# A change to a kernel

A Trainium2 kernel in raw Bass. Each change is traced through the code before it is run; then its result is given, and at the end why.

## The inputs

From the reference program:

~~~python
D_MODEL = 1024
BATCH = 1
SEQ = 512
DEPTH = 1
CHUNK = 64
MIX_WIDTH = D_MODEL
GM_WIDTH = MIX_WIDTH // 2
GM_BLOCK = 128
GM_GROUPS = 4
GM_CH = GM_WIDTH // GM_GROUPS
MLA_HEADS = 8
QK_NOPE = 64
QK_ROPE = 32
QK_DIM = QK_NOPE + QK_ROPE
V_DIM = 64
MLA_WIDTH = MLA_HEADS * V_DIM
Q_LORA = 384
KV_LORA = 256
ROPE_THETA = 10000.0
Q_BLOCK = 128
IN_COLS = 2 * GM_WIDTH + Q_LORA + KV_LORA + QK_ROPE
N_EXPERTS = 64
TOP_K = 8
N_GROUPS = 8
TOPK_GROUPS = 4
EXPERT_FF = 256
SHARED_FF = 256
ROUTED_SCALE = 2.5
EXPERT_BLOCK = 8
EPS = 1e-6
kernel_name = "hybrid_gmlp_mla_moe_adaln_trunk"
_drawn_inputs = setup_inputs
def setup_inputs(seed: int = 0) -> dict:
    key = jax.random.key(seed)
    ks = jax.random.split(key, 32)
    L, D = DEPTH, D_MODEL
    def nrm(k, shape, scale):
        return jax.random.normal(k, shape, dtype=jnp.float32) * scale
    def gain(k, shape):
        return 1.0 + 0.02 * jax.random.normal(k, shape, dtype=jnp.float32)
    offset = jax.random.randint(ks[2], (BATCH, 1), 0, 256, dtype=jnp.int32) * CHUNK
    positions = offset + jnp.arange(SEQ, dtype=jnp.int32)[None, :]
    return {
        "x": nrm(ks[0], (BATCH, SEQ, D), 1.0),
        "c": nrm(ks[1], (BATCH, D), 1.0),
        "positions": positions,
        "norm_mix_g": gain(ks[3], (L, D)),
        "norm_ffn_g": gain(ks[4], (L, D)),
        "w_ada": nrm(ks[5], (L, D, 6 * D), 0.5 * D ** -0.5),
        "b_ada": nrm(ks[6], (L, 6 * D), 0.02),
        "w_in": nrm(ks[7], (L, D, IN_COLS), D ** -0.5),
        "gm_ln_g": gain(ks[8], (L, GM_GROUPS, GM_CH)),
        "gm_ln_b": nrm(ks[9], (L, GM_GROUPS, GM_CH), 0.02),
        "gm_ws": nrm(ks[10], (L, GM_GROUPS, GM_BLOCK, GM_BLOCK), GM_BLOCK ** -0.5),
        "gm_bs": gain(ks[11], (L, GM_GROUPS, GM_BLOCK)),
        "q_a_g": gain(ks[12], (L, Q_LORA)),
        "w_q_up": nrm(ks[13], (L, Q_LORA, MLA_HEADS * QK_DIM), Q_LORA ** -0.5),
        "kv_a_g": gain(ks[14], (L, KV_LORA)),
        "w_kv_up": nrm(ks[15], (L, KV_LORA, MLA_HEADS * (QK_NOPE + V_DIM)), KV_LORA ** -0.5),
        "q_norm_g": gain(ks[16], (L, QK_DIM)),
        "k_norm_g": gain(ks[17], (L, QK_DIM)),
        "out_norm_g": gain(ks[18], (L, MIX_WIDTH)),
        "w_out": nrm(ks[19], (L, MIX_WIDTH, D), MIX_WIDTH ** -0.5),
        "w_router": nrm(ks[20], (L, D, N_EXPERTS), D ** -0.5),
        "router_bias": nrm(ks[21], (L, N_EXPERTS), 0.01),
        "w_exp_gate": nrm(ks[22], (L, N_EXPERTS, D, EXPERT_FF), D ** -0.5),
        "w_exp_up": nrm(ks[23], (L, N_EXPERTS, D, EXPERT_FF), D ** -0.5),
        "w_exp_down": nrm(ks[24], (L, N_EXPERTS, EXPERT_FF, D), EXPERT_FF ** -0.5),
        "w_sh_gate": nrm(ks[25], (L, D, SHARED_FF), D ** -0.5),
        "w_sh_up": nrm(ks[26], (L, D, SHARED_FF), D ** -0.5),
        "w_sh_down": nrm(ks[27], (L, SHARED_FF, D), SHARED_FF ** -0.5),
    }
def setup_inputs(seed=0):
    import zlib
    import numpy as np
    out = dict(_drawn_inputs(seed))
    spreads = {}
    factors = {'norm_mix_g': 4.232,
     'gm_ln_g': 27.906,
     'gm_ln_b': 32.392,
     'gm_bs': 23.117,
     'q_a_g': 8.0,
     'kv_a_g': 4.703,
     'q_norm_g': 5.923,
     'k_norm_g': 8.0,
     'out_norm_g': 3.948,
     'norm_ffn_g': 2.926}
    for name, (base, spread) in spreads.items():
        noise = np.random.default_rng([zlib.crc32(name.encode()), seed]).standard_normal(out[name].shape)
        drawn = base * np.exp(spread * noise) if base else spread * noise
        out[name] = __import__('jax').numpy.asarray(drawn.astype(out[name].dtype))
    for name, factor in factors.items():
        out[name] = (out[name] * factor).astype(out[name].dtype)
    return out
~~~

## The kernel

This version passes the check below. Parts that the changes do not touch are left out, as marked.

~~~python
from contextlib import ExitStack
import numpy as np
import concourse.bass as bass
from concourse import mybir
F32 = mybir.dt.float32
F32R = mybir.dt.float32r
I32 = mybir.dt.int32
ALU = mybir.AluOpType
ACT = mybir.ActivationFunctionType
AX = mybir.AxisListType
P = 128
KB = 1024
# ... lines 13 to 25 left out
def trunk_kernel(nc, a, out):
    S, D = a["x"].shape[1:]
    T = S // P
    C = D // P
    GW = a["gm_ln_g"].shape[1] * a["gm_ln_g"].shape[2]
    GG, GB = a["gm_ws"].shape[1:3]
    QL, KL = a["q_a_g"].shape[1], a["kv_a_g"].shape[1]
    QC, KC = QL // P, KL // P
    QD = a["q_norm_g"].shape[1]
    H = a["w_q_up"].shape[2] // QD
    KVD = a["w_kv_up"].shape[2] // H
    VD = (D - GW) // H
    NOPE = KVD - VD
    ROPE = QD - NOPE
    RH = ROPE // 2
    IN = a["w_in"].shape[2]
    LAT = IN - 2 * GW
    NE, _, FF = a["w_exp_gate"].shape[1:]
    FC = FF // P
    EG = NE // N_GROUPS
    BANK = 512
    ADA = a["w_ada"].shape[2] // BANK
    ADA_FIRST = 4
    HK = C // 2
    MAXX = 32
    NSMALL = 9
    scale = float(QD) ** -0.5
# ... lines 53 to 55 left out
    with ExitStack() as ctx:
# ... lines 57 to 59 left out
        def at(name, kb, shape, dt=F32):
            return nc.alloc_sbuf_tensor_at(name, shape, dt, offset=base + int(kb * KB))
        def sem(name):
            return ctx.enter_context(nc.semaphore(name))
        bank = [ctx.enter_context(nc.psum_tensor(f"bank{i}", [P, BANK], F32)) for i in range(8)]
        x = at("x_sb", 0, [P, T, D])
        mod = at("mod_rows", 16, [P, 6, D])
        GATE1, SH2, G2, GATE2 = 2, 3, 4, 5
        w_u = at("w_u_sb", 40, [P, C, GW])
        w_v = at("w_v_sb", 56, [P, C, GW])
        w_lat = at("w_lat_sb", 72, [P, C, LAT])
        ada_w = [at(f"ada_w{i}", kb, [P, C, BANK]) for i, kb in enumerate((94, 110, 40))]
        h = at("h_sb", 126, [P, T, D])
        hT = at("hT", 143, [P, C, S])
        first_w = [at(f"first_w{i}", kb, [P, HK, D]) for i, kb in enumerate((94, 110, 167, 40))]
# ... lines 75 to 89 stand in the diff
        w_q_high = at("w_q_high", 80, [P, QC, H * QD], F32R)
        w_q_low = at("w_q_low", 126, [P, QC, H * QD], F32R)
        w_kv_high = [at(f"w_kv_high{i}", kb, [P, H * KVD], F32R) for i, kb in enumerate((159, 89))]
        w_kv_low = at("w_kv_low", 135, [P, KC, H * KVD], F32R)
        latT_high = at("latT_high", 56, [P, QC + KC, S], F32R)
# ... lines 95 to 115 stand in the diff
        sco = at("sco", 151, [P, T, NE])
        bia = at("bia", 152, [P, T, NE])
# ... lines 118 to 135 left out
        HC = C // 2
# ... lines 137 to 164 left out
        def small(name, shape, dt=F32):
# ... lines 166 to 169 left out
        ident = small("ident", [P, P])
# ... lines 171 to 175 left out
        part = small("part", [P, 1])
        backward = small("backward", [P, T])
        epsc = small("epsc", [P, 1])
# ... lines 179 to 183 left out
        lnst = small("lnst", [P, T * GG, 6])
        lnmv = small("lnmv", [P, T * GG, 2])
        latss = small("latss", [P, T, 2])
        qkss = small("qkss", [P, 2, T, H])
        oss = small("oss", [P, T, 2])
        xeT_high.append(at("xeT_high1", place[0], [P, C, P], F32R))
        xeT_low.append(at("xeT_low1", place[0] + 4, [P, C, P], F32R))
        ln_g = small("ln_g", [P, GW])
        ln_b = small("ln_b", [P, GW])
        ws_raw = small("ws_raw", [P, GG, GB])
        lsq = at("lsq", 18, [P, QL])
        ws_low = small("ws_low", [P, GG, GB])
        bsT = small("bsT", [P, GG])
        qa_g = small("qa_g", [P, QC])
        kva_g = small("kva_g", [P, KC])
        qn_g = small("qn_g", [P, QD])
        kn_g = small("kn_g", [P, QD])
        on_g = small("on_g", [P, C])
# ... lines 202 to 206 left out
        cos = small("cos", [P, T, RH])
        sin = small("sin", [P, T, RH])
# ... lines 209 to 221 left out
        ld = {n: sem("ld_" + n) for n in ("x", "c", "pos", "gmix", "gffn", "small", "ws", "wlat", "wv", "wu", "wq", "wr", "wsh", "wsd")}
# ... lines 223 to 225 left out
        (consts, dve_step, pool_step, silu_c, rs_ok, col_ok, col_mm, ada_dve, acc_ok, ada_mm, mod_ok, gains_ok,
         ss_ok, std_ok, h_ok, hT_tr, hT_raw, hT_ok, wsT_tr, wsT_ok, proj_mm, proj_ok) = (sem(n) for n in (
            "consts", "dve_step", "pool_step", "silu_c", "rs_ok", "col_ok", "col_mm", "ada_dve", "acc_ok", "ada_mm",
            "mod_ok", "gains_ok", "ss_ok", "std_ok", "h_ok", "hT_tr", "hT_raw", "hT_ok", "wsT_tr", "wsT_ok", "proj_mm", "proj_ok"))
        (stats_ok, vstats_ok, vstd_ok, lstd_ok, lrstd_ok, latn_ok, latT_tr, latT_ok, v_ok, gate_mm, gate_ok, kpe_ok, up_mm, up_ok, sq_ok,
# ... lines 231 to 240 stand in the diff
            "flip_set", "key_ok", "key_tr", "found_ok", "found_tr", "foundT_ok", "flip_mm", "src_ok", "wts_ok", "st_add", "w_ok"))
        (sgu_mm, ssilu_ok, shw_ok, shT_tr, shT_ok, sd_mm, sh_ok) = (sem(n) for n in (
            "sgu_mm", "ssilu_ok", "shw_ok", "shT_tr", "shT_ok", "sd_mm", "sh_ok"))
        ld_gu = [[sem(f"ld_gu{half}_{i}") for i in range(2)] for half in range(2)]
# ... lines 245 to 248 left out
        (d_high_ok, d_low_ok, xe_high_ok, xe_low_ok, hwT_high_ok, hwT_low_ok, gu_mm0, st_y, bias_zero, wup_high_ok, wup_ok, latT_low_ok, wout_high_ok, wout_ok, mixT_high_ok, mixT_low_ok) = (sem(n) for n in (
            "d_high_ok", "d_low_ok", "xe_high_ok", "xe_low_ok", "hwT_high_ok", "hwT_low_ok", "gu_mm0", "st_y", "bias_zero", "wup_high_ok", "wup_ok", "latT_low_ok", "wout_high_ok", "wout_ok", "mixT_high_ok", "mixT_low_ok"))
# ... lines 251 to 272 left out
        apart_sem = {"sp": sem("sp_apart"), "pool": sem("pool_apart")}
# ... lines 274 to 296 left out
        x_dram = a["x"].rearrange("b (t p) d -> p (b t) d", p=P)
# ... lines 298 to 301 left out
        NL = len(lat_cuts)
        V0 = T * NL
        U0 = V0 + T
        NI = T * H
# ... lines 306 to 311 stand in the diff
            sp.dma_start(cT[:], a["c"].rearrange("b (p c) -> p (b c)", c=C)).then_inc(ld["c"], 16)
            w_in_v = a["w_in"][0].rearrange("(p c) n -> p c n", c=C)
            for n in range(ADA_FIRST):
                s, k0 = divmod(n, 2)
                src = w_ada_v[:, k0 * HK:(k0 + 1) * HK, s * D:(s + 1) * D]
# ... lines 317 to 325 left out
            for j in range(ADA_FIRST, ADA):
                i, _ = ada_buffer(j)
# ... lines 328 to 330 left out
                if j == ADA_FIRST + 2:
                    sp.dma_start(w_v[:], w_in_v[:, :, GW:2 * GW]).then_inc(ld["wv"], 16)
                if j == ADA_FIRST + 4:
                    sp.wait_ge(hT_tr, 2 * T)
                    sp.dma_start(w_q[:], a["w_q_up"][0].rearrange("(p c) n -> p c n", c=QC)).then_inc(ld["wq"], 16)
# ... lines 336 to 349 stand in the diff
            sp.wait_ge(out_mm, 2 * T)
            for dst, name in ((ws_g, "w_sh_gate"), (ws_u, "w_sh_up")):
                sp.dma_start(dst[:], a[name][0].rearrange("(p c) n -> p c n", c=C)).then_inc(ld["wsh"], 16)
            sp.wait_ge(h2_ok, T)
            sp.dma_start(h2_dram[(T - 1) * P:T * P, 0:D], h2[:, T - 1]).then_inc(st_h2, 16)
            sp.dma_start(ws_d[:], a["w_sh_down"][0].rearrange("(p c) n -> p c n", c=FC)).then_inc(ld["wsd"], 16)
            def load_gate_up(e, i, half):
                for m, w in enumerate(("w_exp_gate", "w_exp_up")):
                    src = a[w][0, bass.ds(e, 1)].rearrange("o (p c) n -> p (o c) n", c=C)[:, half * HC:(half + 1) * HC, :]
                    sp.dma_start(w_gu[half][i][:, m], src).then_inc(ld_gu[half][i], 16)
            def load_down(e, i):
                src = a["w_exp_down"][0, bass.ds(e, 1)].rearrange("o (p c) n -> p (o c) n", c=FC)
# ... lines 362 to 391 left out
        def _(pool):
# ... lines 393 to 409 left out
            pool.wait_ge(ld["ws"], 16)
            pool.affine_select(out=ws_low[:], in_=ws_raw[:], compare_op=ALU.is_ge, fill=0.0, base=0, pattern=[[0, GG], [-1, GB]], channel_multiplier=1).then_inc(consts, 1)
            for t in range(T):
                pool.wait_ge(proj_ok, (t + 1) * NL)
# ... lines 414 to 426 stand in the diff
            pool.wait_ge(selm_ok, 1)
            pool.affine_select(out=flip[:], in_=ones[:], compare_op=ALU.is_equal, fill=0.0, base=1 - P, pattern=[[1, P]], channel_multiplier=1).then_inc(flip_set, 1)
# ... lines 429 to 473 left out
        def _(pe):
            def three_passes(dst, xh, xl, wh, wl, start, stop):
                pe.matmul(dst, xh, wh, start=start, stop=False)
                pe.matmul(dst, xh, wl, start=False, stop=False)
                return pe.matmul(dst, xl, wh, start=False, stop=stop)
# ... lines 479 to 499 left out
            def projection(i, t, w, n0, n1):
                if i >= 4:
                    pe.wait_ge(proj_ok, i - 3)
                for c in range(C):
                    if i == 0:
                        pe.wait_ge(hT_ok, c + 1)
                    last = pe.matmul(bank[2 + i % 4][:, 0:n1 - n0], hT[:, c, t * P:(t + 1) * P], w[:, c, n0:n1], start=(c == 0), stop=(c == C - 1))
                last.then_inc(proj_mm, 1)
# ... lines 508 to 533 left out
            for c in range(QC + KC):
                for t in range(T):
                    src = lat[:, t, c:QL:QC] if c < QC else lat[:, t, QL + c - QC:QL + KL:KC]
# ... lines 537 to 543 left out
            for t in range(T):
                for m in range(4):
                    i = 4 * t + m
                    if i >= 8:
                        pe.wait_ge(up_ok, i - 7)
                    c0, cn, n0, n1 = (0, QC, m * HQ, (m + 1) * HQ) if m < 2 else (QC, KC, (m - 2) * HV, (m - 1) * HV)
                    tokens = slice(t * P, (t + 1) * P)
                    for c in range(cn):
# ... lines 552 to 583 stand in the diff
                pe.wait_ge(exp_ok, i + 1)
# ... lines 585 to 591 stand in the diff
                pe.wait_ge(pT_ok, i + 1)
                if hd == 0 and t >= 2:
                    pe.wait_ge(o_ok, t - 1)
# ... lines 595 to 629 stand in the diff
                for half in range(2):
                    i = 2 * t + half
                    if i >= 2:
                        pe.wait_ge(h2T_ok, i - 1)
                    for c4 in range(4):
# ... lines 635 to 640 stand in the diff
                    h2_transposes(t + 1)
                pe.wait_ge(h2T_ok, 2 * t + 2)
                for c in range(C):
                    last = pe.matmul(bank[6][:, t * NE:(t + 1) * NE], h2T[:, c, t * P:(t + 1) * P], w_r[:, c, :], start=(c == 0), stop=(c == C - 1))
# ... lines 645 to 775 left out
        def _(act):
# ... lines 777 to 810 left out
            def load_smalls():
                act.dma_start(ws_raw[:], a["gm_ws"].rearrange("l g t s -> t (l g) s")).then_inc(ld["ws"], 16)
                smalls = [
                    (ln_g[:], bcast(a["gm_ln_g"].rearrange("l g c -> l (g c)"), GW)),
                    (ln_b[:], bcast(a["gm_ln_b"].rearrange("l g c -> l (g c)"), GW)),
                    (bsT[:], a["gm_bs"].rearrange("l g t -> t (l g)")),
                    (qa_g[:], a["q_a_g"].rearrange("l (p c) -> p (l c)", c=QC)),
# ... lines 818 to 824 stand in the diff
                for dst, src in smalls:
                    act.dma_start(dst, src, allow_slow_non_contiguous=True).then_inc(ld["small"], 16)
            for t in range(T):
                for m, (n0, n1) in enumerate(lat_cuts):
# ... lines 829 to 848 left out
            def gelu(dst, i, t):
                act.wait_ge(proj_mm, i + 1)
                act.activation(dst[:, t, :], bank[2 + i % 4][:, 0:GW], ACT.Gelu).then_inc(proj_ok, 1)
# ... lines 852 to 854 left out
            for c in range(QC + KC):
                act.wait_ge(latT_tr, c + 1)
                gain = qa_g[:, c:c + 1] if c < QC else kva_g[:, c - QC:c - QC + 1]
                if c == 0:
                    act.wait_ge(ld["small"], 16 * NSMALL)
                    act.wait_ge(ada_dve, ADA)
# ... lines 861 to 866 stand in the diff
                for m in range(4):
                    i = 4 * t + m
                    act.wait_ge(up_mm, i + 1)
                    if m < 2:
                        act.copy(q[:, t, m * HH:(m + 1) * HH, :], bank[i % 8][:, 0:HH * QD].rearrange("p (h d) -> p h d", h=HH)).then_inc(up_ok, 1)
                    else:
# ... lines 873 to 895 stand in the diff
                if i >= NPB:
                    act.wait_ge(pT_tr, i - NPB + 1)
                act.activation(prob[i % NPB][:, 0:(t + 1) * P], bank[i % NSB][:, 0:(t + 1) * P], ACT.Exp, bias=nmax[:, t, hd:hd + 1],
                               accum_out=den[:, t, hd:hd + 1]).then_inc(exp_ok, 1)
            def prob_copy(i):
                t, hd = divmod(i, H)
# ... lines 902 to 922 stand in the diff
            for t in range(T - 1):
                std2(t)
# ... lines 925 to 1034 left out
        def _(dve):
            steps = [0]
            def link(ins):
                steps[0] += 1
                ins.then_inc(dve_step, 1)
                dve.wait_ge(dve_step, steps[0])
# ... lines 1041 to 1086 left out
            def ada_block(j):
# ... lines 1088 to 1094 left out
                for c in range(1, C):
                    ins = dve.scalar_tensor_tensor(acc[n % 3][:], w[:, c, :], cact[:, c:c + 1], acc[n % 3][:], ALU.mult, ALU.add)
# ... lines 1097 to 1110 left out
            for t in range(T):
                ada_block(ADA_FIRST + 1 + t)
                lat_sums(t)
                if t == 2:
                    dve.wait_ge(wsT_tr, 1)
                    dve.tensor_copy(ws_raw[:], bank[6][:].rearrange("p (g n) -> p g n", g=GG)).then_inc(wsT_ok, 1)
            dve.wait_ge(lstd_ok, 2)
            dve.reciprocal(latss[:], latss[:]).then_inc(lrstd_ok, 1)
            for j in range(ADA_FIRST + T + 1, ADA):
                ada_block(j)
# ... lines 1121 to 1178 stand in the diff
                dve.wait_ge(s_mm, i + 1)
                link(dve.memset(bank[i % NSB][0:CHUNK, t * P + CHUNK:(t + 1) * P], NEG))
                dve.tensor_reduce(nmax[:, t, hd:hd + 1], bank[i % NSB][:, 0:(t + 1) * P], AX.X, ALU.max, negate=True).then_inc(nmax_ok, 1)
            def outputs(t):
                dve.wait_ge(av_mm, (t + 1) * H)
# ... lines 1184 to 1229 stand in the diff
            dve.wait_ge(sco_ok, 1)
            dve.wait_ge(st_h2, 16 * T)
            dve.wait_ge(h2T_tr, 2 * T)
            link(dve.tensor_tensor(bia[:], sco[:], rbias[:].unsqueeze(1).to_broadcast([P, T, NE]), ALU.add))
# ... lines 1234 to 1432 left out
~~~

## The check

Each version is built for the chip and then run in the instruction-level simulator with its race detector on. The run must end, and the outputs must be finite and agree with the reference within bounds. A version can fail by a data race, a semaphore race, a deadlock, NaN or inf, wrong values, a read of memory that it has not written, or a refusal by the build. The simulator fills memory that was never written with NaN and refuses most reads of bytes that still belong to an earlier tile.

## Change 1, to the kernel above

~~~diff
--- before.py
+++ after.py
@@ -75,15 +75,17 @@
         acc_sh1 = at("acc_sh1", 159, [P, D])
         acc_g1 = at("acc_g1", 28, [P, D])
         bias0 = [at(f"bias0_{i}", kb, [P, BANK]) for i, kb in enumerate((163, 165, 16))]
-        u = at("u_sb", 159, [P, T, GW])
+        u = at("u_sb", 16, [P, T, GW])
         v = at("v_sb", 167, [P, T, GW])
+        vn = at("vn_sb", 175, [P, T, GW])
         lat = at("lat_sb", 175, [P, T, LAT])
         w_q = at("w_q_sb", 126, [P, QC, H * QD])
         w_kv = at("w_kv_sb", 135, [P, KC, H * KVD])
         q = at("q_sb", 96, [P, T, H, QD])
         k = at("k_sb", 108, [P, T, H, QD])
-        sq = at("sq_sb", 120, [P, 2, H, QD])
-        rt = [at(f"rope_t{i}", 120 + 2 * i, [P, T, H, RH]) for i in range(4)]
+        sq = [at(f"sq_sb{i}", 6 * i, [P, 2, H, QD]) for i in range(2)]
+        rt = [[at(f"rope_t{s}_{i}", kb + 0.5 * i, [P, H, RH]) for i in range(4)] for s, kb in enumerate((12, 124))]
+        turn = [[at(f"turn{s}_{i}", 14 + s + 0.25 * i, [P, T, RH]) for i in range(4)] for s in range(2)]
         vv = at("vv_sb", 72, [P, T, H, VD])
         qT = at("qT", 80, [P, H, S])
         kT = at("kT", 159, [P, H, S])
@@ -95,21 +97,21 @@
         latT_low = [at(f"latT_low{i}", kb, [P, S], F32R) for i, kb in enumerate((66, 68, 70, 163, 165))]
         assert (QC, KC) == (3, 2)
         NPB = 3
-        NSB, NTB = 4, 2
+        NSB, NTB = 3, 2
+        FILL = 3
         prob = [at(f"prob{i}", 112 + 2 * i, [P, S]) for i in range(NPB)]
         probT = [at(f"probT{i}", 118 + 2 * i, [P, S]) for i in range(NPB)]
-        mixed = at("mixed", 143, [P, T, D])
-        osq = at("osq", 130, [P, D])
+        mixed = at("mixed", 0, [P, T, D])
+        osq = at("osq", 124, [P, GW])
         w_out = at("w_out_sb", 40, [P, C, D])
-        w_out_high = [at(f"w_out_high{i}", kb, [P, C // 4, D], F32R) for i, kb in enumerate((96, 104, 175, 134))]
+        w_out_high = [at(f"w_out_high{i}", kb, [P, C // 4, D], F32R) for i, kb in enumerate((96, 104, 126, 134))]
         w_out_low = at("w_out_low", 40, [P, C, D], F32R)
-        mixT_high = at("mixT_high", 80, [P, C, S], F32R)
-        mixT_low = at("mixT_low", 159, [P, C, S], F32R)
-        h2 = at("h2_sb", 143, [P, T, D])
+        mixT_high = [at(f"mixT_high{i}", kb, [P, C, 2 * P], F32R) for i, kb in enumerate((143, 159))]
+        mixT_low = [at(f"mixT_low{i}", kb, [P, C, 2 * P], F32R) for i, kb in enumerate((151, 167))]
+        h2 = at("h2_sb", 80, [P, T, D])
         h2T = at("h2T", 112, [P, C, S])
-        w_r = at("w_r_sb", 128, [P, C, NE])
-        xtmp = at("xtmp", 130, [P, D])
-        gffn = at("gffn", 124, [P, D])
+        w_r = at("w_r_sb", 183, [P, C, NE])
+        gffn = at("gffn", 175, [P, D])
         ws_g = at("ws_g", 159, [P, C, FF])
         ws_u = at("ws_u", 167, [P, C, FF])
         ws_d = at("ws_d", 175.5, [P, FC, D])
@@ -231,10 +233,10 @@
          ssq_ok, qstd_ok, ang_ok, trig_ok, qk_ok, qkT_tr, qkT_ok) = (sem(n) for n in (
             "stats_ok", "vstats_ok", "vstd_ok", "lstd_ok", "lrstd_ok", "latn_ok", "latT_tr", "latT_ok", "v_ok", "gate_mm", "gate_ok", "kpe_ok",
             "up_mm", "up_ok", "sq_ok", "ssq_ok", "qstd_ok", "ang_ok", "trig_ok", "qk_ok", "qkT_tr", "qkT_ok"))
-        (s_mm, nmax_ok, exp_ok, pT_tr, pT_ok, av_mm, o_ok, mix_v, oss_ok, ostd_ok, orstd_ok, mix_ok, mixT_tr, out_mm,
+        (s_mm, nmax_ok, exp_ok, pT_tr, pT_ok, av_mm, o_ok, u_ok, oss_ok, ostd_ok, wout_gain, ld_x2, mixT_tr, out_mm,
          x1_ok, ss2_ok, std2_ok, h2_ok, st_h2, h2T_tr, h2T_ok, rt_mm, sco_ok, selm_ok, pos_mm, lmat_ok, list_mm,
          list_ok) = (sem(n) for n in (
-            "s_mm", "nmax_ok", "exp_ok", "pT_tr", "pT_ok", "av_mm", "o_ok", "mix_v", "oss_ok", "ostd_ok", "orstd_ok", "mix_ok",
+            "s_mm", "nmax_ok", "exp_ok", "pT_tr", "pT_ok", "av_mm", "o_ok", "u_ok", "oss_ok", "ostd_ok", "wout_gain", "ld_x2",
             "mixT_tr", "out_mm", "x1_ok", "ss2_ok", "std2_ok", "h2_ok", "st_h2", "h2T_tr", "h2T_ok", "rt_mm",
             "sco_ok", "selm_ok", "pos_mm", "lmat_ok", "list_mm", "list_ok"))
         flip_set, key_ok, key_tr, found_ok, found_tr, foundT_ok, flip_mm, src_ok, wts_ok, st_add, w_ok = (sem(n) for n in (
@@ -306,6 +308,12 @@
         EXTRA0 = NE // 2
         HW = HC // 2
         ups = [(w_q_high[:], w_q_low[:], w_q[:])] + [(w_kv_high[c][:], w_kv_low[:, c], w_kv[:, c]) for c in range(KC)]
+        MIXED = ((0, 1), (0, 0), (1, 0), (1, 1), (2, 0), (2, 1), (3, 0), (3, 1))
+        MIXED_BANK = (FILL, FILL, FILL, FILL, FILL, 4, 5, 6)
+        MIXED_AT = {2 * H + 1 + 2 * n: n for n in range(4)}
+        OUT_BANKS = ((0, 1), (2, 7), (4, 5))
+        U_LAST = {(H * tt - 2) // 2 - 1: tt for tt in range(1, T)}
+        GATE_AT = {3 * H // 2 + g: g for g in range(GG)}
         block = ctx.enter_context(nc.Block())
         @block.sync
         def _(sp):
@@ -336,14 +344,18 @@
                     sp.dma_start(w_kv[:], a["w_kv_up"][0].rearrange("(p c) n -> p c n", c=KC)).then_inc(ld["wq"], 16)
             sp.wait_ge(ada_dve, ADA)
             sp.dma_start(w_u[:], w_in_v[:, :, 0:GW]).then_inc(ld["wu"], 16)
-            w_out_v = a["w_out"][0].rearrange("(p c) n -> p c n", c=C)
+            w_out_v = a["w_out"][0].rearrange("(c p) n -> p c n", p=P)
             sp.wait_ge(up_mm, 4 * T)
             sp.dma_start(w_out[:, C // 2:C], w_out_v[:, C // 2:C]).then_inc(ld_wout[1], 16)
             sp.wait_ge(proj_mm, U0 + T)
             sp.dma_start(w_out[:, 0:C // 2], w_out_v[:, 0:C // 2]).then_inc(ld_wout[0], 16)
             sp.dma_start(w_r[:], a["w_router"][0].rearrange("(p c) n -> p c n", c=C)).then_inc(ld["wr"], 16)
-            sp.wait_ge(qk_ok, 2)
+            sp.wait_ge(gate_mm, GG)
             sp.dma_start(gffn[:], bcast(a["norm_ffn_g"], D)).then_inc(ld["gffn"], 16)
+            for t in range(T):
+                sp.wait_ge(mixT_tr, 2 * t + 2)
+                sp.wait_ge(oss_ok, t + 1)
+                sp.dma_start(x[:, t], x_dram[:, t]).then_inc(ld["x"] if t < 2 else ld_x2, 16)
             for t in range(T - 1):
                 sp.wait_ge(h2_ok, t + 1)
                 sp.dma_start(h2_dram[t * P:(t + 1) * P, 0:D], h2[:, t]).then_inc(st_h2, 16)
@@ -414,13 +426,21 @@
                 if t == 0:
                     pool.wait_ge(ada_dve, ADA)
                 pool.tensor_copy(k[:, t, :, NOPE:QD], lat[:, t, QL + KL:LAT].unsqueeze(1).to_broadcast([P, H, ROPE])).then_inc(kpe_ok, 1)
-            pool.wait_ge(qk_ok, 2)
+            pool.wait_ge(v_ok, 1)
+            pool.wait_ge(ld["small"], 16 * NSMALL)
+            pool.wait_ge(mod_ok, 2)
             for n, i in enumerate((2, 3, 0, 1)):
                 if n % 2 == 0:
                     pool.wait_ge(ld_wout[i // 2], 16)
                 if n == 2:
                     pool.wait_ge(qkT_tr, 4 * T)
                 part_of = slice(i * (C // 4), (i + 1) * (C // 4))
+                for c in range(i * (C // 4), (i + 1) * (C // 4)):
+                    last = pool.tensor_scalar(w_out[:, c], w_out[:, c], on_g[:, c:c + 1], None, ALU.mult)
+                last.then_inc(wout_gain, 1)
+                pool.wait_ge(wout_gain, 2 * n + 1)
+                pool.tensor_tensor(w_out[:, part_of], w_out[:, part_of], mod[:, GATE1].unsqueeze(1).to_broadcast([P, C // 4, D]), ALU.mult).then_inc(wout_gain, 1)
+                pool.wait_ge(wout_gain, 2 * n + 2)
                 pool.tensor_copy(w_out_high[i][:], w_out[:, part_of]).then_inc(wout_high_ok, 1)
                 pool.wait_ge(wout_high_ok, n + 1)
                 pool.tensor_tensor(w_out_low[:, part_of], w_out[:, part_of], w_out_high[i][:].bitcast(F32), ALU.subtract).then_inc(wout_ok, 1)
@@ -552,32 +572,59 @@
                         wh, wl = (w_q_high[:, c, n0:n1], w_q_low[:, c, n0:n1]) if m < 2 else (w_kv_high[c][:, n0:n1], w_kv_low[:, c, n0:n1])
                         last = three_passes(bank[i % 8][:, 0:n1 - n0], latT_high[:, c0 + c, tokens], latT_low[c0 + c][:, tokens], wh, wl, c == 0, c == cn - 1)
                     last.then_inc(up_mm, 1)
-            pe.wait_ge(ld["wu"], 16)
-            pe.wait_ge(up_ok, 4 * T)
-            for t in range(T):
-                projection(U0 + t, t, w_u, 0, GW)
-            def head_transposes(s, src):
-                pe.wait_ge(qk_ok, s + 1)
-                for t in range(T):
-                    for half in range(2):
-                        i = s * 2 * T + 2 * t + half
-                        if i >= 4:
-                            pe.wait_ge(qkT_ok, i - 3)
-                        for hh in range(4):
-                            last = pe.transpose(bank[2 + i % 4][0:QD, hh * P:(hh + 1) * P], src[:, t, half * 4 + hh, :], ident[:])
-                        last.then_inc(qkT_tr, 1)
-            pe.wait_ge(proj_ok, U0 + T)
-            head_transposes(0, q)
-            pe.wait_ge(v_ok, 1)
-            for g in range(GG):
-                pe.matmul(bank[(7, 0, 1, 6)[g]][:], ws_raw[:, g, :], v[:, :, g * P:(g + 1) * P], start=True, stop=True).then_inc(gate_mm, 1)
-            head_transposes(1, k)
-            pe.wait_ge(qkT_ok, 4 * T)
-            pe.wait_ge(gate_ok, GG)
+            def head_transposes(t):
+                for j, (src, half) in enumerate(((q, 0), (q, 1), (k, 0), (k, 1))):
+                    n = 4 * t + j
+                    if j % 2 == 0:
+                        pe.wait_ge(qk_ok, 2 * t + j // 2 + 1)
+                    if t < 2:
+                        pe.wait_ge(up_ok, 4 * t + 9 + j)
+                    else:
+                        pe.wait_ge(qkT_ok, n - 3)
+                    for hh in range(4):
+                        last = pe.transpose(bank[j if t == 0 else 4 + j][0:QD, hh * P:(hh + 1) * P], src[:, t, half * 4 + hh, :], ident[:])
+                    last.then_inc(qkT_tr, 1)
+            def u_part(t, c):
+                if c == 0:
+                    if t == 0:
+                        pe.wait_ge(ld["wu"], 16)
+                        pe.wait_ge(qkT_ok, 4)
+                    else:
+                        pe.wait_ge(proj_ok, U0 + t)
+                ins = pe.matmul(bank[FILL][:, 0:GW], hT[:, c, t * P:(t + 1) * P], w_u[:, c, :], start=(c == 0), stop=(c == C - 1))
+                if c == C - 1:
+                    ins.then_inc(proj_mm, 1)
+            def gate(g):
+                if g == 0:
+                    pe.wait_ge(proj_ok, U0 + T)
+                    pe.wait_ge(v_ok, 1)
+                else:
+                    pe.wait_ge(gate_ok, g)
+                pe.matmul(bank[FILL][:], ws_raw[:, g, :], vn[:, :, g * P:(g + 1) * P], start=True, stop=True).then_inc(gate_mm, 1)
+            def mixed_transposes(n):
+                t, half = MIXED[n]
+                if n == 0:
+                    pe.wait_ge(gate_ok, GG)
+                elif n <= 4:
+                    pe.wait_ge(mixT_low_ok, n)
+                if half:
+                    pe.wait_ge(o_ok, t + 1)
+                for c4 in range(4):
+                    c = half * 4 + c4
+                    last = pe.transpose(bank[MIXED_BANK[n]][:, c4 * P:(c4 + 1) * P], mixed[:, t, c * P:(c + 1) * P], ident[:])
+                last.then_inc(mixT_tr, 1)
+            head_transposes(0)
+            head_transposes(1)
+            for c in range(C):
+                u_part(0, c)
+            head_transposes(2)
+            head_transposes(3)
             def scores(i):
                 t, hd = divmod(i, H)
                 if i >= NSB:
                     pe.wait_ge(exp_ok, i - NSB + 1)
+                if i == 0:
+                    pe.wait_ge(qkT_ok, 4)
                 pe.matmul(bank[i % NSB][:, 0:(t + 1) * P], qT[0:QD, hd, t * P:(t + 1) * P], kT[0:QD, hd, 0:(t + 1) * P], start=True, stop=True).then_inc(s_mm, 1)
             def prob_transposes(i):
                 t, hd = divmod(i, H)
@@ -585,7 +632,7 @@
                 if i >= NTB:
                     pe.wait_ge(pT_ok, i - NTB + 1)
                 for kb in range(t + 1):
-                    last = pe.transpose(bank[NSB + i % NTB][:, kb * P:(kb + 1) * P], prob[i % NPB][:, kb * P:(kb + 1) * P], ident[:])
+                    last = pe.transpose(bank[FILL + 1 + i % NTB][:, kb * P:(kb + 1) * P], prob[i % NPB][:, kb * P:(kb + 1) * P], ident[:])
                 last.then_inc(pT_tr, 1)
             def weighted_values(i):
                 t, hd = divmod(i, H)
@@ -595,35 +642,47 @@
                 for kb in range(t + 1):
                     last = pe.matmul(bank[6 + t % 2][:, hd * VD:(hd + 1) * VD], probT[i % NPB][:, kb * P:(kb + 1) * P], vv[:, kb, hd, :], start=(kb == 0), stop=(kb == t))
                 last.then_inc(av_mm, 1)
+            filler = [(t, c) for t in range(1, T) for c in range(C)]
+            def fill(n):
+                for _ in range(min(n, len(filler))):
+                    u_part(*filler.pop(0))
             for i in range(NSB - 1):
                 scores(i)
+            fill(2)
+            pe.wait_ge(qkT_ok, 4 * T)
             prob_transposes(0)
             for i in range(NI):
                 if i + NSB - 1 < NI:
                     scores(i + NSB - 1)
+                fill(2)
+                if i in GATE_AT:
+                    gate(GATE_AT[i])
+                if i in MIXED_AT:
+                    mixed_transposes(MIXED_AT[i])
                 if i + 1 < NI:
                     prob_transposes(i + 1)
                 weighted_values(i)
-            pe.wait_ge(mix_ok, 1)
-            pe.wait_ge(mix_v, 1)
-            for c in range(C):
-                if c >= 6:
-                    pe.wait_ge(mixT_low_ok, c - 5)
-                for t in range(T):
-                    last = pe.transpose(bank[c % 6][:, t * P:(t + 1) * P], mixed[:, t, c::C], ident[:])
-                last.then_inc(mixT_tr, 1)
+            for n in range(4, 2 * T):
+                mixed_transposes(n)
             pe.wait_ge(wout_ok, 4)
-            pe.wait_ge(mixT_low_ok, C)
-            for t in range(T):
-                tokens = slice(t * P, (t + 1) * P)
+            for t in range(T):
+                tokens = slice(t % 2 * P, (t % 2 + 1) * P)
                 for m in range(2):
                     i = 2 * t + m
                     cols = slice(m * BANK, (m + 1) * BANK)
-                    if i >= 4:
-                        pe.wait_ge(x1_ok, i - 3)
-                    for c in range(C):
-                        last = three_passes(bank[i % 4][:], mixT_high[:, c, tokens], mixT_low[:, c, tokens],
-                                            w_out_high[c // 2][:, c % 2, cols], w_out_low[:, c, cols], c == 0, c == C - 1)
+                    if i == 1:
+                        pe.wait_ge(o_ok, T)
+                    if i == 2:
+                        pe.wait_ge(mixT_low_ok, 2 * T - 1)
+                    if i >= 3:
+                        pe.wait_ge(x1_ok, i - 2)
+                    if i == 4:
+                        pe.wait_ge(mixT_low_ok, 2 * T)
+                    for half in range(2):
+                        for c4 in range(4):
+                            c = half * 4 + c4
+                            last = three_passes(bank[OUT_BANKS[i % 3][half]][:], mixT_high[t // 2][:, c, tokens], mixT_low[t // 2][:, c, tokens],
+                                                w_out_high[c // 2][:, c % 2, cols], w_out_low[:, c, cols], c4 == 0, c4 == 3)
                     last.then_inc(out_mm, 1)
             def h2_transposes(t):
                 pe.wait_ge(h2_ok, t + 1)
@@ -635,6 +694,7 @@
                         last = pe.transpose(bank[4 + i % 2][:, c4 * P:(c4 + 1) * P], h2[:, t, half * 4 + c4::C], ident[:])
                     last.then_inc(h2T_tr, 1)
             pe.wait_ge(ld["wr"], 16)
+            pe.wait_ge(x1_ok, 6)
             h2_transposes(0)
             for t in range(T):
                 if t + 1 < T:
@@ -818,7 +878,7 @@
                     (kva_g[:], a["kv_a_g"].rearrange("l (p c) -> p (l c)", c=KC)),
                     (qn_g[:], bcast(a["q_norm_g"], QD)),
                     (kn_g[:], bcast(a["k_norm_g"], QD)),
-                    (on_g[:], a["out_norm_g"].rearrange("l (p c) -> p (l c)", c=C)),
+                    (on_g[:], a["out_norm_g"].rearrange("l (c p) -> p (l c)", p=P)),
                     (rbias[:], bcast(a["router_bias"], NE)),
                 ]
                 assert len(smalls) == NSMALL
@@ -861,6 +921,9 @@
                 act.activation(latT_high[:, c, :], bank[2 + c][:], ACT.Copy, scale=gain).then_inc(latT_ok, 1)
             act.wait_ge(vstats_ok, 1)
             act.activation(lnmv[:, :, 1], lnmv[:, :, 1], ACT.Sqrt, bias=epsc[:]).then_inc(vstd_ok, 1)
+            def qk_std(t):
+                act.wait_ge(ssq_ok, 2 * t + 2)
+                act.activation(qkss[:, :, t, :], qkss[:, :, t, :], ACT.Sqrt, bias=epsc[:], scale=1.0 / QD).then_inc(qstd_ok, 1)
             act.wait_ge(kpe_ok, T)
             HH = H // 2
             for t in range(T):
@@ -873,23 +936,36 @@
                         src = bank[i % 8][:].rearrange("p (h d) -> p h d", h=HH)
                         act.copy(k[:, t, (m - 2) * HH:(m - 1) * HH, 0:NOPE], src[:, :, 0:NOPE])
                         act.copy(vv[:, t, (m - 2) * HH:(m - 1) * HH, :], src[:, :, NOPE:KVD]).then_inc(up_ok, 1)
+                    if m == 1 and t in (1, 2):
+                        qk_std(t - 1)
                 for s, z in enumerate((q, k)):
-                    if t:
-                        act.wait_ge(ssq_ok, 2 * (t - 1) + s + 1)
+                    if t >= 2:
+                        act.wait_ge(ssq_ok, 2 * (t - 2) + s + 1)
                     act.wait_ge(up_ok, 4 * t + 2 * s + 2)
-                    act.activation(sq[:, s], z[:, t], ACT.Square).then_inc(sq_ok, 1)
-            act.wait_ge(ssq_ok, 2 * T)
-            act.activation(qkss[:], qkss[:], ACT.Sqrt, bias=epsc[:], scale=1.0 / QD).then_inc(qstd_ok, 1)
-            act.wait_ge(gains_ok, 1)
-            for t in range(T):
-                gelu(u, U0 + t, t)
-            for i in range(4 * T):
-                s, r = divmod(i, 2 * T)
-                t, half = divmod(r, 2)
-                act.wait_ge(qkT_tr, i + 1)
-                if s and r == 0:
-                    act.wait_ge(gate_ok, GG)
-                act.copy((qT, kT)[s][0:QD, half * 4:half * 4 + 4, t * P:(t + 1) * P], bank[2 + i % 4][0:QD, :].rearrange("p (h n) -> p h n", h=4)).then_inc(qkT_ok, 1)
+                    act.activation(sq[t % 2][:, s], z[:, t], ACT.Square).then_inc(sq_ok, 1)
+            qk_std(2)
+            def head_copies(t):
+                for j in range(4):
+                    half = j % 2
+                    act.wait_ge(qkT_tr, 4 * t + j + 1)
+                    act.copy((qT, kT)[j // 2][0:QD, half * 4:half * 4 + 4, t * P:(t + 1) * P], bank[j if t == 0 else 4 + j][0:QD, :].rearrange("p (h n) -> p h n", h=4)).then_inc(qkT_ok, 1)
+            head_copies(0)
+            head_copies(1)
+            qk_std(3)
+            act.wait_ge(proj_mm, U0 + 1)
+            act.activation(u[:, 0], bank[FILL][:, 0:GW], ACT.Gelu).then_inc(proj_ok, 1)
+            head_copies(2)
+            head_copies(3)
+            def u_copy(t):
+                act.wait_ge(proj_mm, U0 + t + 1)
+                act.copy(u[:, t], bank[FILL][:, 0:GW]).then_inc(proj_ok, 1)
+            def u_gelu():
+                act.wait_ge(proj_ok, U0 + T)
+                act.activation(u[:, 1:T], u[:, 1:T], ACT.Gelu).then_inc(u_ok, 1)
+            def mixed_high(n):
+                t, half = MIXED[n]
+                act.wait_ge(mixT_tr, n + 1)
+                act.copy(mixT_high[t // 2][:, half * 4:half * 4 + 4, t % 2 * P:(t % 2 + 1) * P], bank[MIXED_BANK[n]][:].rearrange("p (c n) -> p c n", c=4)).then_inc(mixT_high_ok, 1)
             def exponential(i):
                 t, hd = divmod(i, H)
                 act.wait_ge(nmax_ok, i + 1)
@@ -902,21 +978,22 @@
                 act.wait_ge(pT_tr, i + 1)
                 if i >= NPB:
                     act.wait_ge(av_mm, i - NPB + 1)
-                act.copy(probT[i % NPB][:, 0:(t + 1) * P], bank[NSB + i % NTB][:, 0:(t + 1) * P]).then_inc(pT_ok, 1)
+                act.copy(probT[i % NPB][:, 0:(t + 1) * P], bank[FILL + 1 + i % NTB][:, 0:(t + 1) * P]).then_inc(pT_ok, 1)
             exponential(0)
             for i in range(NI):
                 if i + 1 < NI:
                     exponential(i + 1)
                 prob_copy(i)
-            act.wait_ge(oss_ok, 1)
+                if i in U_LAST:
+                    u_copy(U_LAST[i])
+                    if U_LAST[i] == T - 1:
+                        u_gelu()
+                if i in MIXED_AT:
+                    mixed_high(MIXED_AT[i])
+            for n in range(4, 2 * T):
+                mixed_high(n)
+            act.wait_ge(oss_ok, T)
             act.activation(oss[:], oss[:], ACT.Sqrt, bias=epsc[:], scale=1.0 / GW).then_inc(ostd_ok, 1)
-            act.wait_ge(orstd_ok, 1)
-            for t in range(T):
-                last = act.activation(mixed[:, t, GW:D], mixed[:, t, GW:D], ACT.Copy, scale=oss[:, t, 1:2])
-            last.then_inc(mix_ok, 1)
-            for c in range(C):
-                act.wait_ge(mixT_tr, c + 1)
-                act.activation(mixT_high[:, c, :], bank[c % 6][:], ACT.Copy, scale=on_g[:, c:c + 1]).then_inc(mixT_high_ok, 1)
             def std2(t):
                 act.wait_ge(ss2_ok, t + 1)
                 act.activation(ss[:, t:t + 1], ss[:, t:t + 1], ACT.Sqrt, bias=epsc[:], scale=1.0 / D).then_inc(std2_ok, 1)
@@ -1121,58 +1198,62 @@
             for i, (high, low, whole) in enumerate(ups):
                 dve.wait_ge(wup_high_ok, i + 1)
                 dve.tensor_tensor(low, whole, high.bitcast(F32), ALU.subtract).then_inc(wup_ok, 1)
+            def v_sums(t):
+                dve.wait_ge(proj_ok, V0 + t + 1)
+                for g in range(GG):
+                    last = dve.bn_stats(lnst[:, t * GG + g, :], v[:, t, g * P:(g + 1) * P])
+                link(last)
+                for g in range(GG):
+                    last = dve.bn_aggr(lnmv[:, t * GG + g, :], lnst[:, t * GG + g, :])
+                return last
+            for t in range(T - 1):
+                v_sums(t)
             for c in range(QC + KC):
                 dve.wait_ge(latT_ok, c + 1)
                 gain = qa_g[:, c:c + 1] if c < QC else kva_g[:, c - QC:c - QC + 1]
                 dve.scalar_tensor_tensor(latT_low[c][:], bank[2 + c][:], gain, latT_high[:, c, :].bitcast(F32), ALU.mult, ALU.subtract).then_inc(latT_low_ok, 1)
-            for t in range(T):
-                dve.wait_ge(proj_ok, V0 + t + 1)
-                for g in range(GG):
-                    last = dve.bn_stats(lnst[:, t * GG + g, :], v[:, t, g * P:(g + 1) * P])
-            link(last)
-            for i in range(T * GG):
-                last = dve.bn_aggr(lnmv[:, i, :], lnst[:, i, :])
-            last.then_inc(vstats_ok, 1)
+            v_sums(T - 1).then_inc(vstats_ok, 1)
+            dve.wait_ge(ld["small"], 16 * NSMALL)
+            dve.wait_ge(trig_ok, 2)
+            link(dve.tensor_scalar(qn_g[:], qn_g[:], scale, None, ALU.mult))
+            for s, gain in enumerate((qn_g, kn_g)):
+                for i, (wave, r0) in enumerate(((cos, NOPE), (sin, NOPE + RH), (sin, NOPE), (cos, NOPE + RH))):
+                    dve.tensor_tensor(turn[s][i][:], wave[:], gain[:, r0:r0 + RH].unsqueeze(1).to_broadcast([P, T, RH]), ALU.mult)
+            link(dve.tensor_tensor(qn_g[:, 0:NOPE], qn_g[:, 0:NOPE], kn_g[:, 0:NOPE], ALU.mult))
             dve.wait_ge(vstd_ok, 1)
             link(dve.reciprocal(lnmv[:, :, 1], lnmv[:, :, 1]))
-            dve.wait_ge(ld["small"], 16 * NSMALL)
+            dve.wait_ge(kpe_ok, T)
             for t in range(T):
                 for g in range(GG):
                     s = t * GG + g
-                    last = dve.tensor_scalar(v[:, t, g * P:(g + 1) * P], v[:, t, g * P:(g + 1) * P], lnmv[:, s, 0:1], lnmv[:, s, 1:2], ALU.subtract, ALU.mult)
+                    last = dve.tensor_scalar(vn[:, t, g * P:(g + 1) * P], v[:, t, g * P:(g + 1) * P], lnmv[:, s, 0:1], lnmv[:, s, 1:2], ALU.subtract, ALU.mult)
             link(last)
-            link(dve.tensor_tensor(v[:], v[:], ln_g[:].unsqueeze(1).to_broadcast([P, T, GW]), ALU.mult))
-            dve.tensor_tensor(v[:], v[:], ln_b[:].unsqueeze(1).to_broadcast([P, T, GW]), ALU.add).then_inc(v_ok, 1)
-            link(dve.tensor_scalar(qn_g[:], qn_g[:], scale, None, ALU.mult))
-            for i in range(2 * T):
-                t, s = divmod(i, 2)
-                dve.wait_ge(sq_ok, i + 1)
-                dve.tensor_reduce(qkss[:, s, t, :], sq[:, s], AX.X, ALU.add).then_inc(ssq_ok, 1)
-            dve.wait_ge(qstd_ok, 1)
-            link(dve.reciprocal(qkss[:], qkss[:]))
-            dve.wait_ge(trig_ok, 2)
-            dve.wait_ge(ssq_ok, 2 * T)
-            for s, (z, gain) in enumerate(((q, qn_g), (k, kn_g))):
-                for t in range(T):
+            def normed_turned(t):
+                for s in range(2):
+                    dve.wait_ge(sq_ok, 2 * t + s + 1)
+                    dve.tensor_reduce(qkss[:, s, t, :], sq[t % 2][:, s], AX.X, ALU.add).then_inc(ssq_ok, 1)
+                dve.wait_ge(qstd_ok, t + 1)
+                link(dve.reciprocal(qkss[:, :, t, :], qkss[:, :, t, :]))
+                for s, z in enumerate((q, k)):
                     last = dve.tensor_tensor(z[:, t], z[:, t], qkss[:, s, t, :].unsqueeze(2).to_broadcast([P, H, QD]), ALU.mult)
                 link(last)
-                for t in range(T):
-                    last = dve.tensor_tensor(z[:, t], z[:, t], gain[:].unsqueeze(1).to_broadcast([P, H, QD]), ALU.mult)
-                link(last)
-                z1, z2 = z[:, :, :, NOPE:NOPE + RH], z[:, :, :, NOPE + RH:QD]
-                cb = cos[:].unsqueeze(2).to_broadcast([P, T, H, RH])
-                sb_ = sin[:].unsqueeze(2).to_broadcast([P, T, H, RH])
-                dve.tensor_tensor(rt[0][:], z1, cb, ALU.mult)
-                dve.tensor_tensor(rt[1][:], z2, sb_, ALU.mult)
-                dve.tensor_tensor(rt[2][:], z1, sb_, ALU.mult)
-                link(dve.tensor_tensor(rt[3][:], z2, cb, ALU.mult))
-                dve.tensor_tensor(z1, rt[0][:], rt[1][:], ALU.subtract)
-                dve.tensor_tensor(z2, rt[2][:], rt[3][:], ALU.add).then_inc(qk_ok, 1)
-                dve.wait_ge(qk_ok, s + 1)
-            dve.wait_ge(proj_ok, U0 + T)
-            for g in range(GG):
+                dve.tensor_tensor(q[:, t, :, 0:NOPE], q[:, t, :, 0:NOPE], qn_g[:, 0:NOPE].unsqueeze(1).to_broadcast([P, H, NOPE]), ALU.mult)
+                for s, z in enumerate((q, k)):
+                    z1, z2 = z[:, t, :, NOPE:NOPE + RH], z[:, t, :, NOPE + RH:QD]
+                    for i, part in enumerate((z1, z2, z1, z2)):
+                        last = dve.tensor_tensor(rt[s][i][:], part, turn[s][i][:, t].unsqueeze(1).to_broadcast([P, H, RH]), ALU.mult)
+                    link(last)
+                    dve.tensor_tensor(z1, rt[s][0][:], rt[s][1][:], ALU.subtract)
+                    dve.tensor_tensor(z2, rt[s][2][:], rt[s][3][:], ALU.add).then_inc(qk_ok, 1)
+            for t in range(T):
+                normed_turned(t)
+            link(dve.tensor_tensor(vn[:], vn[:], ln_g[:].unsqueeze(1).to_broadcast([P, T, GW]), ALU.mult))
+            dve.tensor_tensor(vn[:], vn[:], ln_b[:].unsqueeze(1).to_broadcast([P, T, GW]), ALU.add).then_inc(v_ok, 1)
+            def gated(g):
                 dve.wait_ge(gate_mm, g + 1)
-                dve.scalar_tensor_tensor(mixed[:, :, g * P:(g + 1) * P], bank[(7, 0, 1, 6)[g]][:].rearrange("p (t n) -> p t n", t=T), bsT[:, g:g + 1],
+                if g == 0:
+                    dve.wait_ge(u_ok, 1)
+                dve.scalar_tensor_tensor(mixed[:, :, g * P:(g + 1) * P], bank[FILL][:].rearrange("p (t n) -> p t n", t=T), bsT[:, g:g + 1],
                                          u[:, :, g * P:(g + 1) * P], ALU.add, ALU.mult).then_inc(gate_ok, 1)
             def row_max(i):
                 t, hd = divmod(i, H)
@@ -1184,46 +1265,59 @@
                 link(dve.reciprocal(den[:, t, :], den[:, t, :]))
                 dve.tensor_tensor(mixed[:, t, GW:D].rearrange("p (h d) -> p h d", h=H), bank[6 + t % 2][:].rearrange("p (h d) -> p h d", h=H),
                                   den[:, t, :].unsqueeze(2).to_broadcast([P, H, VD]), ALU.mult).then_inc(o_ok, 1)
+            def square_sums(t):
                 dve.wait_ge(o_ok, t + 1)
+                dve.wait_ge(gate_ok, GG)
                 for s in range(2):
-                    last = dve.tensor_tensor_reduce(osq[:, s * GW:(s + 1) * GW], mixed[:, t, s * GW:(s + 1) * GW], mixed[:, t, s * GW:(s + 1) * GW], 1.0, 0.0, ALU.mult, ALU.add, oss[:, t, s:s + 1])
-                if t < T - 1:
-                    link(last)
-                else:
-                    last.then_inc(oss_ok, 1)
-            dve.wait_ge(gate_ok, GG)
+                    last = dve.tensor_tensor_reduce(osq[:], mixed[:, t, s * GW:(s + 1) * GW], mixed[:, t, s * GW:(s + 1) * GW], 1.0, 0.0, ALU.mult, ALU.add, oss[:, t, s:s + 1])
+                    if s == 0:
+                        link(last)
+                last.then_inc(oss_ok, 1)
+                dve.wait_ge(oss_ok, t + 1)
+            def mixed_low(n):
+                t, half = MIXED[n]
+                dve.wait_ge(mixT_high_ok, n + 1)
+                part = (slice(None), slice(half * 4, half * 4 + 4), slice(t % 2 * P, (t % 2 + 1) * P))
+                dve.tensor_tensor(mixT_low[t // 2][part], bank[MIXED_BANK[n]][:].rearrange("p (c n) -> p c n", c=4), mixT_high[t // 2][part].bitcast(F32), ALU.subtract).then_inc(mixT_low_ok, 1)
             for i in range(NI):
                 row_max(i)
                 if i % H == 3 and i > H:
                     outputs(i // H - 1)
+                if i - 2 in GATE_AT:
+                    gated(GATE_AT[i - 2])
+                if i - 3 in MIXED_AT:
+                    mixed_low(MIXED_AT[i - 3])
+                if i in (NI - 4, NI - 2):
+                    square_sums((i - NI + 4) // 2)
             outputs(T - 1)
-            dve.wait_ge(ostd_ok, 1)
-            dve.reciprocal(oss[:], oss[:]).then_inc(orstd_ok, 1)
-            dve.wait_ge(orstd_ok, 1)
-            for t in range(T):
-                last = dve.tensor_scalar(mixed[:, t, 0:GW], mixed[:, t, 0:GW], oss[:, t, 0:1], None, ALU.mult)
-            last.then_inc(mix_v, 1)
-            for c in range(C):
-                dve.wait_ge(mixT_high_ok, c + 1)
-                dve.scalar_tensor_tensor(mixT_low[:, c, :], bank[c % 6][:], on_g[:, c:c + 1], mixT_high[:, c, :].bitcast(F32), ALU.mult, ALU.subtract).then_inc(mixT_low_ok, 1)
+            for n in range(4, 2 * T):
+                mixed_low(n)
+            square_sums(T - 2)
+            square_sums(T - 1)
             dve.wait_ge(ld["gffn"], 16)
             dve.wait_ge(mod_ok, ADA - ADA_FIRST)
             dve.scalar_tensor_tensor(mod[:, G2], mod[:, G2], 1.0, gffn[:], ALU.add, ALU.mult).then_inc(gains_ok, 1)
             dve.wait_ge(gains_ok, 2)
             def residual(t):
+                if t == 0:
+                    dve.wait_ge(ld["x"], 48)
+                if t == 2:
+                    dve.wait_ge(ld_x2, 32)
                 for m in range(2):
                     i = 2 * t + m
                     cols = slice(m * BANK, (m + 1) * BANK)
                     dve.wait_ge(out_mm, i + 1)
-                    dve.tensor_tensor(xtmp[:, cols], bank[i % 4][:], mod[:, GATE1, cols], ALU.mult).then_inc(x1_ok, 1)
-                    dve.wait_ge(x1_ok, i + 1)
-                    link(dve.tensor_tensor(x[:, t, cols], x[:, t, cols], xtmp[:, cols], ALU.add))
+                    link(dve.scalar_tensor_tensor(x[:, t, cols], bank[OUT_BANKS[i % 3][0]][:], oss[:, t, 0:1], x[:, t, cols], ALU.mult, ALU.add))
+                    dve.scalar_tensor_tensor(x[:, t, cols], bank[OUT_BANKS[i % 3][1]][:], oss[:, t, 1:2], x[:, t, cols], ALU.mult, ALU.add).then_inc(x1_ok, 1)
+                dve.wait_ge(x1_ok, 2 * t + 2)
                 dve.tensor_tensor_reduce(h2[:, t], x[:, t], x[:, t], 1.0, 0.0, ALU.mult, ALU.add, ss[:, t:t + 1]).then_inc(ss2_ok, 1)
             def norm2(t):
                 dve.wait_ge(std2_ok, t + 1)
                 link(dve.reciprocal(ss[:, t:t + 1], ss[:, t:t + 1]))
                 link(dve.scalar_tensor_tensor(h2[:, t], x[:, t], ss[:, t:t + 1], mod[:, G2], ALU.mult, ALU.mult))
                 dve.tensor_tensor(h2[:, t], h2[:, t], mod[:, SH2], ALU.add).then_inc(h2_ok, 1)
+            dve.wait_ge(ostd_ok, 1)
+            link(dve.reciprocal(oss[:], oss[:]))
             for t in range(T):
                 residual(t)
                 norm2(t)
~~~

### Trace

1. The diff, in order.
   - Buffers: `u` 16, `vn` 175, `sq` 0/6, `rt` 12/124, `turn` 14/15, `mixed` 0, `osq` 124, `w_out_high[2]` 126, `mixT_high` 143/159, `mixT_low` 151/167, `h2` 80, `w_r` 183, `gffn` 175; `xtmp` removed; `NSB` 3, `FILL` 3.
   - Semaphores: `u_ok`, `wout_gain`, `ld_x2` added; `mix_v`, `orstd_ok`, `mix_ok` removed.
   - Schedule tables `MIXED`, `MIXED_BANK`, `MIXED_AT`, `OUT_BANKS`, `U_LAST`, `GATE_AT`.
   - SP: new `w_out` row order, `gffn` after `gate_mm`, `x` reloaded.
   - Pool: gain and GATE1 folded into `w_out`.
   - PE: per-token-block head transposes, u projection as filler, gates and mixed transposes inside attention, two-bank output sums.
   - ACT: `on_g` layout, split std, `u_copy`/`u_gelu`, `mixed_high`.
   - DVE: `v_sums`, `turn`, `normed_turned`, `gated`, `square_sums`, `mixed_low`, new `residual`.

2. Low memory. `x` is 4·1024·4 = 16 KiB at 0..16. `sq` takes 0..12, `rt[0]` 12..14, `turn` 14..16 and `mixed` 0..16. `outputs(0)` writes `mixed[:, 0, GW:]` at bytes 2..4 KiB, after DVE's own reads of `sq` and `rt`. The x reload waits `mixT_tr >= 2t+2` and `oss_ok >= t+1`. `MIXED` places both halves of block t within the first 2t+2 entries, so the PE and DVE readers of that row are finished. `ld["x"]` goes 16 → 48, matching `dve.wait_ge(ld["x"], 48)`, and `ld_x2` reaches 32. Early readers of `x` are in left-out lines.

3. `u` at 16..24 covers mod rows 0 and 1. GATE1 is row 2, at 24..28, so Pool's operand is untouched. `vn` 175..183 lies on `lat` (175..185.5). DVE waits `kpe_ok >= T` before writing, and its own `latT_ok` waits follow PE's transposes of `lat`.

4. Head transposes. At t=0, bank j waits `up_ok >= 9+j`, which is item 8+j in bank j. At t=1, banks 4+j wait 13+j. At t=2, n=8 waits `qkT_ok >= 5`, the copy of n=4 from bank 4. `u_part(0,0)` in bank 3 waits `qkT_ok >= 4`, which drains bank 3. The `kT` copy covers `v` at 167..175; `qk_ok` comes after the linked writes of `vn`, which closes that overlap.

5. Could ACT and DVE block each other on the statistics? `qk_std(0)` needs `ssq_ok` 2, from `sq_ok` 1 and 2 given at t=0. `sq` for t=2 waits `ssq_ok` 1 and 2, t=3 waits 3 and 4. `qk_std(2)` needs 6, from squares at t=2, and `qk_std(3)` follows eight head copies that need only `qk_ok` 4. The chain moves forward.

6. Filler. 24 parts: two before the loop, two per trip. `u` block 1 ends at trip 2, block 2 at 6, block 3 at 10; `U_LAST` gives 2, 6, 10. At trip 3, `u_part(2,0)` waits `proj_ok` U0+2, given by ACT after `prob_copy(2)`, whose transposes were issued in trip 1. Gates fall at 12..15. `gate(1)` in trip 13 needs `gated(0)` at DVE index 14, after `row_max(14)`, and `scores(14)` was issued in trip 12. No cycle.

7. Mixed transposes at trips 17, 19, 21, 23. n=0 needs `gate_ok` 4, from DVE index 17, whose `scores(17)` was issued in trip 15. n=1 in trip 19 needs `mixed_low(0)` at DVE index 20, and `scores(20)` was issued in trip 18. n=3 needs `o_ok` 2, given at DVE index 19. Tail: bank 4 and 5 users ended with `pT_ok` 32, and n=7 in bank 6 waits `o_ok` 4.

8. Output sums. i=0 uses banks 0,1, whose last scores were exponentiated before `pT_ok` 32. i=1 uses 2,7 after `o_ok` 4. i=2 uses 4,5 after `mixT_low_ok` 7, which is n=5 and n=6. i=3 waits `x1_ok` 1; i=4 waits `mixT_low_ok` 8. DVE links the first bank read before the second increments `x1_ok`. Router transposes on 4,5 wait `x1_ok` 6, which is i=5. Each accumulation has its own bank, so start flags do not collide. The scale algebra matches: gain and gate are in the weight, 1/rms is applied per half.

9. Pool. `wout_gain` is waited at 2n+1 and 2n+2, matching two increments per part. `w_out_high[2]` at 126..134 is written after `up_mm` 16 allowed the load. `h2T` (112..128) meets it at 126..128, but the h2 transposes sit behind all output matmuls on PE, and MATMULs complete in program order according to the Trainium skill's TensorE page.

10. Top of the map: is anything near 183 shared? `gffn` 175..179 waits `gate_mm` 4, after the last `vn` read. `w_r = at("w_r_sb", 183, [P, C, NE])` has 8·64·4 = 2048 bytes, 183..185. `ws_d = at("ws_d", 175.5, [P, FC, D])` has 2·1024·4 = 8192 bytes, 175.5..183.5. The two overlap in 183..183.5, exactly `w_r[:, 0:2, :]`. Before the change `w_r` sat at 128..130, clear of it.

11. What orders them? SP runs `sp.wait_ge(h2_ok, T)`, then the last h2 store, then `sp.dma_start(ws_d[:], ...)`. Between these lines nothing waits for `rt_mm`, `sco_ok` or any `h2T` semaphore. PE's last router product, t=3, reads `w_r[:, c, :]` for c=0..7 only after `pe.wait_ge(h2T_ok, 8)`. Those copies follow `h2_transposes(3)`, which itself starts at `pe.wait_ge(h2_ok, 4)`. Both the DMA write and the t=3 read hang from the same event `h2_ok` 4 and neither waits for the other. SP's earlier waits (`out_mm` 8, `h2_ok` 1..4) cover no router matmul. `ld["wr"]` orders only the first load. The t=2 product may be exposed as well, since `norm2(3)` waits only for its own chain.

12. Does a later wait elsewhere close it? The issuing queue is SP, and its lines from the `out_mm` wait through the `ws_d` load are all printed. No wait on another engine can hold back a DMA already issued. The overlap is inside one SBUF partition and spans all 128 partitions.

13. Weighing. The traced waits show no cycle, and bank reuse is closed by the lines quoted. The one open place is certain on every schedule as missing order: the DMA write of `ws_d` over bytes 183..183.5 KiB against PE reads of `w_r` chunks 0 and 1. Wrong router scores could follow, but the race detector should report the unordered pair first. The forecast is a data race.

Verdict before the run: it fails with a data race (chance of passing: 4 in 100).

### Result

The version failed with a data race.

~~~text
RaceCondition: Single-core race (core 0)
WRITE(ws_d_132) without proper synchronization with prior op READ(w_r_sb_128) which is PE instruction #861, but this WRITE is only synchronized with PE instructions through #820. The current op is SDMA packets on HWDGE queue of SP (qSPDynamicHW) engines 0,1,2,3,4,5,6,7,8,9,10,11,12,13,14,15 (#42 on engine 0).
Prior Instruction I-2341 :  PE Matmult wait:S[h2T_ok]>=6 out=[dt.float32@bank6_set+128:[[512, 128], [1, 64]]] in=[dt.float32@w_r_sb_128_set:[[512, 128], [1, 64]], dt.float32@h2T_127_set+256:[[4096, 128], [1, 128]]] start_tensor_calc=True stop_tensor_calc=False tile_size=(128, 128) tile_position=(0, 0) 
Current Instruction I-322 :  SP DMACopy out=[dt.float32@ws_d_132_set:[[2048, 128], [1, 2048]]] in=[dt.float32@in_w_sh_down_set:[[2048, 128], [1, 2048]]] queue=qSPDynamicHW mode=Copy oob_is_err=True cce_op=AluOpType.bypass single_packet=False ant_dge_precooked=True  update:S[ld_wsd]+=16
~~~

## Trying a fix

Steps 10 and 11 found this fault. The blocked write is SP's I-322 into `ws_d`; the prior read is PE #861, I-2341, of `w_r` at the t=2 product (`h2T_ok`>=6). SP's ordering reaches only #820. The repair must make SP wait until router reads end.

~~~diff
--- before.py
+++ after.py
@@ -365,4 +365,5 @@
             sp.wait_ge(h2_ok, T)
             sp.dma_start(h2_dram[(T - 1) * P:T * P, 0:D], h2[:, T - 1]).then_inc(st_h2, 16)
+            sp.wait_ge(sco_ok, 1)
             sp.dma_start(ws_d[:], a["w_sh_down"][0].rearrange("(p c) n -> p c n", c=FC)).then_inc(ld["wsd"], 16)
             def load_gate_up(e, i, half):
~~~

DVE reads all of `sco` after `sco_ok` 1, so that count likely follows every router product, and the `ws_d` load then follows the last `w_r` read. The final h2 store stays before the wait, and the router needs no later SP load, so no cycle shows. The producer of `sco_ok` is left out. The main remaining risk is a second overlap, of the moved `h2`, `w_r` or `mixT` buffers with tensors whose lines are left out. Chance of passing: 70 in 100.

The patched version passed the check.

The run confirms that an SP wait for `sco_ok` ends the reported race; the patched version was not run on a chip. The patch cures the fault and gives up loading `ws_d` while the router runs. "The repair must make SP wait" is too strong: an address for `w_r` clear of `ws_d` would also do. That `sco_ok` follows every router product, and that the router needs no later SP load, rest partly on left-out lines.

## Why change 1 failed

The deciding rule is that accesses to the same bytes by two engines, or by an engine and a DMA, need an order between them when at least one is a write; here a chain of waits has to give it. It comes from the message and from the Trainium skill's architecture page, which says that engines run independently and synchronize only through semaphores. A chip could therefore load `ws_d` over router weights before later products read them, giving wrong scores. Before the change, separate addresses protected these lines, so no wait was needed.

The trace in hindsight. The forecast was right. Steps 10 and 11 decide the case, and both hold. Step 11 centred on t=3 and left t=2 as "may be exposed as well". The result settles that doubt: the reported read is the t=2 product, and PE's order shows why, since `h2_transposes(3)` precedes it. Step 2 left the early readers of `x` open because their lines are left out. The patched version keeps the changed bank schedule and waits of steps 4 to 8, and the check accepts them. That settles them for the simulator only.

To carry over. When a buffer moves in a hand-placed SBUF map, compare its byte range with that of every buffer that may share its bytes, earlier or later. For each overlap, find the order, direct or through a chain of waits, that puts the last use of the earlier contents, here the last router product, before the first write of the later ones, here the `ws_d` load.
